# A change to a kernel

A Trainium2 kernel in raw Bass. Each change is traced through the code before it is run; then its result is given, and at the end why.

## The inputs

From the reference program:

~~~python
D_MODEL = 1024
BATCH = 1
SEQ = 512
DEPTH = 2
N_EVEN = (DEPTH + 1) // 2
N_ODD = DEPTH // 2
HG_HEADS = 4
HG_DK = 128
HG_DV = 128
HG_WIDTH = HG_HEADS * HG_DK
HG_CHUNK = 32
CV_CH = D_MODEL - HG_HEADS * HG_DV
CV_K = 31
IN_COLS = 4 * HG_WIDTH + 2 * CV_CH
POOL_WINDOWS = (2, 4, 8, 16)
POOL_GROUPS = len(POOL_WINDOWS)
POOL_CH = D_MODEL // POOL_GROUPS
MEM_LEN = 256
XA_HEADS = 4
XA_DH = D_MODEL // XA_HEADS
D_FF = -(-(8 * D_MODEL) // (3 * 256)) * 256
ALPHA = (2 * DEPTH) ** 0.25
BETA = (8 * DEPTH) ** -0.25
LN_EPS = 1e-5
RMS_EPS = 1e-6
N_A_LAYERS = DEPTH // 2
N_B_LAYERS = DEPTH - N_A_LAYERS
GLA_HEADS = 4
GLA_KEY_DIM = D_MODEL // 2
GLA_VAL_DIM = D_MODEL
GLA_HK = GLA_KEY_DIM // GLA_HEADS
GLA_HV = GLA_VAL_DIM // GLA_HEADS
GLA_GATE_RANK = 16
GLA_GATE_NORM = 16.0
GLA_CHUNK = 64
A_PROJ = 2 * GLA_KEY_DIM + 2 * GLA_VAL_DIM + GLA_GATE_RANK
SWA_HEAD_DIM = 64
SWA_Q_HEADS = D_MODEL // SWA_HEAD_DIM
SWA_GROUP = 8
SWA_KV_HEADS = SWA_Q_HEADS // SWA_GROUP
def setup_inputs(seed=0):
    out = dict(first_inputs(seed))
    for name, value in second_inputs(seed + 1).items():
        if name != "x":
            out[name + "_2"] = value
    return out
def setup_inputs(seed=0):
    import zlib
    import numpy as np
    out = dict(_drawn_inputs(seed))
    spreads = {}
    factors = {'lb_param': 4.502,
     'mem_ln_g': 8.0,
     'mem_ln_b': 3.469,
     'hg_norm_g': 8.0,
     'cv_b': 5.804,
     'cv_ln_g': 8.0,
     'cv_ln_b': 8.0,
     'pool_scale': 6.3,
     'a_onorm_2': 4.872,
     'kv_norm_2': 8.0,
     'b_sinks_2': 35.172,
     'ln_mlp_2': 3.784,
     'ln_final_2': 7.449}
    for name, (base, spread) in spreads.items():
        noise = np.random.default_rng([zlib.crc32(name.encode()), seed]).standard_normal(out[name].shape)
        drawn = base * np.exp(spread * noise) if base else spread * noise
        out[name] = __import__('jax').numpy.asarray(drawn.astype(out[name].dtype))
    for name, factor in factors.items():
        out[name] = (out[name] * factor).astype(out[name].dtype)
    return out
~~~

## The kernel

This version passes the check below. Parts that the changes do not touch are left out, as marked.

~~~python
import math
from contextlib import ExitStack
import numpy as np
import concourse.bass as bass
from concourse import mybir
F32 = mybir.dt.float32
F32R = mybir.dt.float32r
U32 = mybir.dt.uint32
ACT = mybir.ActivationFunctionType
ALU = mybir.AluOpType
AX = mybir.AxisListType
D, T, P = 1024, 512, 128
# ... lines 13 to 22 left out
LN_EPS, RMS_EPS = 1e-5, 1e-6
# ... lines 24 to 81 left out
FILL = {}
def side(n):
    return (n + (n > UNITS["skv"])) % 2
def plan_banks():
    used, full = [0] * 8, [0] * 8
    def fill(key, bank, unit=None):
        FILL[key] = (bank, used[bank], 0, unit, full[bank] + 1, 0)
        used[bank] += 1
        full[bank] += unit is None
    def loop(trips, units_per_trip, fills):
        per = [sum(f[1] == b for f in fills) for b in range(8)]
        per_full = [sum(f[1] == b and f[2] is None for f in fills) for b in range(8)]
        u, v = list(used), list(full)
        for key, b, unit in fills:
            FILL[key] = (b, u[b], per[b], unit, v[b] + 1, per_full[b] if unit is None else units_per_trip)
            u[b] += 1
            v[b] += unit is None
# ... lines 99 to 108 left out
    def token_pair(stage, p, tiles):
        n = UNITS[stage] + 2 * p + 1
        for t in range(tiles):
            fill((stage, p, t), t if tiles == TT else 2 * (n % 2) + t, n if t == tiles - 1 else None)
# ... lines 113 to 130 left out
    def recurrence():
        def unit(j):
# ... lines 133 to 141 left out
        unit(0)
        for h in range(HEADS):
# ... lines 144 to 146 left out
            unit(2 * h + 1)
            if h + 1 < HEADS:
                open_head(h + 1)
                unit(2 * h + 2)
# ... lines 151 to 160 left out
        def step(h):
            if h < HEADS:
                fill((name, "s", h, 0), 4)
                fill((name, "s", h, 1), 5)
            if h >= 2:
                for d in range(2):
                    fill((name, "o", h - 2, d), 2 * (h % 2) + d)
            if 1 <= h <= HEADS:
                fill((name, "pT", h - 1, 0), 6)
                fill((name, "pT", h - 1, 1), 7)
# ... lines 171 to 211 left out
    norm("memn")
# ... lines 213 to 258 left out
    fill(("skv", 0, 0), 4)
    fill(("skv", 0, 1), 5, UNITS["skv"])
    norm("r2", False)
    pair("sq", 0)
    fill(("svT", 0), 4)
    for it in range(SWA_ITEMS + 2):
        swa(it)
    for j in range(1, 4):
        pair("so", j)
    norm("r3", False)
    chunks("mlp1", False)
    norm("fin", False, behind_downs=True)
LOOP_TRIPS = {True: (FFN_CHUNKS - 1) // 2, False: (MLP_CHUNKS - 2) // 2}
FILLER = {"mixn0": "mk1a", "xan0": "mk1b", "ffnn0": "mv1a", "mixn1": "mv1b"}
SUMMED = 2
POOL_TILES = 4 * KT
# ... lines 275 to 280 stand in the diff
plan_banks()
def slot(c):
    return (c + sum(s < c for s in SPARE)) % 2
def at(i, per, c):
    return c if i is None else i * per + c
class Tally:
    def __init__(self, eng, sem):
        self.eng, self.sem, self.n, self.i, self.per = eng, sem, 0, None, 0
    def step(self, ins):
        ins.then_inc(self.sem, 1)
        self.n += 1
        return self.n
    def wait(self, n=None):
        self.eng.wait_ge(self.sem, at(self.i, self.per, self.n if n is None else n))
    def enter(self, i, per):
        self.i, self.per, self.start = i, per, self.n
# ... lines 297 to 303 left out
    def next(self, name, k=1):
        self.n[name] = self.n.get(name, 0) + k
        self.eng.wait_ge(self.sems[name], self.n[name])
    def skip(self, name, k):
        self.n[name] = self.n.get(name, 0) + k
SIGNALS = [
# ... lines 310 to 314 left out
    "mean_ready",
    "var_ready",
    "rstd_ready",
    "zn_ready",
# ... lines 319 to 334 left out
def build(nc, x, mem, params, consts, table, w_gk2, sinks, w, out):
    scratch = nc.dram_tensor("rel_scratch", [16, P, 384], F32, kind="Internal").ap()
    with ExitStack() as ctx:
        def sb(stack, name, shape, dt=F32):
            return stack.enter_context(nc.sbuf_tensor(name, shape, dt))
        def new_sem(name):
            return ctx.enter_context(nc.semaphore(name))
# ... lines 342 to 353 left out
        act_steps, dve_steps, out_stored = new_sem("act_steps"), new_sem("dve_steps"), new_sem("out_stored")
# ... lines 355 to 390 left out
        rstd = sb(ctx, "rstd", [P, T])
# ... lines 392 to 484 left out
        def bank(key):
            return banks[FILL[key][0]]
        def wait_full(eng, key, i=None):
            b, _, _, unit, n, per = FILL[key]
            if unit is None:
                eng.wait_ge(bank_full[b], at(i, per, n))
            else:
                eng.wait_ge(unit_used, at(i, per, unit + 1))
        def wait_free(eng, key, i=None):
# ... lines 494 to 496 left out
        def wait_drained(eng, key, i=None):
            b, n, per = FILL[key][:3]
            eng.wait_ge(bank_free[b], at(i, per, n + 1))
        def free(ins, key):
            ins.then_inc(bank_free[FILL[key][0]], 1)
# ... lines 502 to 505 left out
        def pair_keys(stage, n=4):
# ... lines 507 to 513 left out
        def _(sp):
# ... lines 515 to 517 left out
            for k in range(2):
                a = slice(k * half // 2, (k + 1) * half // 2)
# ... lines 520 to 539 left out
        def _(pool):
# ... lines 541 to 569 left out
            for g in range(8):
                heads = slice(2 * g, 2 * g + 2)
# ... lines 572 to 579 left out
        def _(pe):
# ... lines 581 to 587 left out
            def full(ins, key):
                b, _, _, unit, _, _ = FILL[key]
                ins.then_inc(bank_full[b] if unit is None else unit_used, 1)
# ... lines 591 to 621 left out
            def token_half(stage, p, half, src, tiles):
                c = UNITS[stage] + 2 * p + half
                pe.wait_ge(w_lo_ready, c + 1)
                for t in range(tiles):
# ... lines 626 to 657 left out
            def layer_norm_sums(name, x_at, wait_tile, tiles=KT, all_tiles=False):
# ... lines 659 to 712 left out
            def recurrence():
                def unit(j):
# ... lines 715 to 876 left out
                def step(h):
                    if h < HEADS:
                        wait_drained(pe, (f"xq{l}", h, 1))
                        for g in range(2):
                            key = (name, "s", h, g)
                            wait_free(pe, key)
                            for t in range(2):
                                for d in range(2):
                                    f = 2 * h + d
                                    last = mm(bank(key)[:, t * MEM:(t + 1) * MEM],
                                              qf[:, f, (2 * g + t) * P:(2 * g + t + 1) * P], keys[l][:, f, :], d == 0, d == 1)
                            full(last, key)
                    if h >= 2:
                        g = h - 2
                        if g == 0:
                            seen.next("values_lo", MT)
                        if h >= HEADS:
                            out_tiles(l, range(2 * (h - HEADS), 2 * (h - HEADS) + 2))
                        for mt in range(MT):
                            wait_drained(pe, (name, "pT", g, mt))
                        for d in range(2):
                            key = (name, "o", g, d)
                            wait_free(pe, key)
                            for mt in range(MT):
                                v = g * 2 * P + d * P
                                last = mm3(bank(key)[:, :], (values_hi[mt][:, v:v + P],
                                                             values_lo[l][:, mt * D + v:mt * D + v + P]),
                                           (pT[:, g % 2, mt, :], pTl[:, g % 2, mt, :]), mt == 0, mt == 1)
                            full(last, key)
                    if 1 <= h <= HEADS:
                        g = h - 1
                        seen.next("p_ready")
                        for mt in range(MT):
                            key = (name, "pT", g, mt)
                            wait_free(pe, key)
                            for t in range(TT):
                                last = pe.transpose(bank(key)[:, t * P:(t + 1) * P],
                                                    pr[:, g % 2, t, mt * P:(mt + 1) * P], ident[:, :])
                            full(last, key)
# ... lines 916 to 973 left out
            for key, src in ((("memn", "mean"), sum_x), (("memn", "sq"), sq[:, 0, :])):
# ... lines 975 to 989 left out
            def mixed(j, tiles, ready=None):
                c = UNITS["mixo"] + j
                if tiles[0] == 0:
# ... lines 993 to 995 left out
                for k in tiles:
# ... lines 997 to 1014 left out
            def pool_values(g):
# ... lines 1016 to 1020 left out
                for k in range(2):
                    tile_ready(2 * g + k)
                    h, l_ = xtile(2 * g + k)
                    for half in range(2):
                        key = ("pool", "z", g, half)
                        for s in range(2):
                            a = slice((2 * half + s) * P, (2 * half + s + 1) * P)
# ... lines 1028 to 1092 left out
            for t in range(TT):
                last = mm(bank(("r0", "tok"))[:, t:t + 1], rstd[:, t * P:(t + 1) * P], ident[:, 0:1], True, True)
# ... lines 1095 to 1098 left out
            for h in range(HEADS):
                r = slice(32 * h, 32 * h + 32)
# ... lines 1101 to 1131 left out
            def swa(it):
# ... lines 1133 to 1136 left out
                if it < SWA_ITEMS:
# ... lines 1138 to 1143 left out
                    for n in range(2):
# ... lines 1145 to 1147 left out
                        for j in range(2):
                            r = slice(64 * j, 64 * j + 64)
# ... lines 1150 to 1155 left out
                for m, tiles in SO_TILES.get(it, ()):
                    half_unit("so", 0, m, tiles, xtile, head_ready)
# ... lines 1158 to 1188 left out
            def half_unit(stage, j, m, tiles, src, ready=None):
                c = UNITS[stage] + j
                if tiles[0] == 0:
                    pe.wait_ge(w_lo_ready, c + 1)
                    wait_free(pe, (stage, j, m))
                for k in tiles:
# ... lines 1195 to 1204 left out
            def values_inside(k):
                sums_r2(k)
                if k == KT - 1:
                    wait_drained(pe, ("skv", 0, 1))
                    wait_free(pe, ("svT", 0))
                    for t in range(TT):
                        a = slice(t * P, (t + 1) * P)
# ... lines 1212 to 1225 left out
        def _(act):
            seen = Seen(act, sem)
            steps = Tally(act, act_steps)
            def give(ins, name):
                ins.then_inc(sem[name], 1)
            def split_hi(c, i=None, per=0, ahead=0):
# ... lines 1232 to 1240 left out
                if i is None and c - 1 in SPARE:
                    act.wait_ge(unit_used, c - 2)
                elif c >= 2:
                    act.wait_ge(unit_used, at(i, per, c - 1 - ahead))
                act.activation(w_hi[:, slot(c), :], w_raw[:, c % 2, :], ACT.Copy).then_inc(w_hi_ready, 1)
            def drain(key, dst, src, func=ACT.Copy, i=None, **kw):
                wait_full(act, key, i)
                free(act.activation(dst, src, func, **kw), key)
# ... lines 1249 to 1255 left out
            def high(k, src, scale=None, dst=None):
                kw = {} if scale is None else {"scale": scale}
                give(act.activation((xh if dst is None else dst)[:, k, :], src, ACT.Copy, **kw), "x_hi")
            def square(k, src):
                if k == 2 or k >= 4:
                    seen.next("sq_used")
                give(act.activation(sq[:, k % 2, :], src, ACT.Square), "sq_ready")
            def root_mean_square(key, n):
                wait_full(act, key)
                free(act.activation(rstd[:, :], bank(key)[:, :], ACT.Ln, scale=1.0 / n, bias=eps[:, :]), key)
                wait_drained(act, key)
                give(act.activation(rstd[:, :], rstd[:, :], ACT.Exp, scale=-0.5), "rstd_ready")
            def inverse_root(dst, name):
                steps.step(act.activation(dst, dst, ACT.Ln))
                steps.wait()
                give(act.activation(dst, dst, ACT.Exp, scale=-0.5), name)
            def mean_stats(name, n, count=T, split=None):
                if split:
                    split_hi(split)
                key = (name, "mean")
# ... lines 1276 to 1292 stand in the diff
                def copy_out(j):
                    if stage[:2] == "mk":
                        f = 4 * "ab".index(stage[3]) + 2 * j
                        drain_pair(stage, j, lambda m: mk1[:, f + m, :], MEM)
                    else:
                        f = 512 * "ab".index(stage[3])
                        for t in range(MT * j):
                            drain((stage, 0, t), mv1[:, t * D + f:t * D + f + T], bank((stage, 0, t))[:, :])
                if stage and not between:
                    split_hi(n + 3)
                for k in range(KT):
                    if between:
                        between(k, copy_out)
                    elif stage:
                        if k == 2:
                            copy_out(0)
                    seen.next("zn_ready")
                    give(act.activation(xs[:, k, :], xs[:, k, :], ACT.Identity, scale=col(f"{param}_g{l}", k),
                                        bias=col(f"{param}_b{l}", k)), "xn_ready")
                    then(k)
# ... lines 1313 to 1386 left out
            def recurrence():
                def prepare(h):
# ... lines 1389 to 1394 left out
                    give(act.activation(henb[:, :], hb[:, h, :], ACT.Exp, scale=-1.0), "eb_ready")
# ... lines 1396 to 1407 left out
                def scaled_rows(h):
# ... lines 1409 to 1411 left out
                    for t in range(TT):
                        a = slice(t * P, (t + 1) * P)
                        last = act.activation(mean[:, a], bank(key)[:, a], ACT.Square, accum_out=rsum[:, h % 2, t:t + 1])
                    steps.step(last)
                    steps.wait()
                    steps.step(act.activation(r, rsum[:, h % 2, :], ACT.Ln, scale=1.0 / P, bias=eps[:, :]))
                    steps.wait()
                    steps.step(act.activation(r, r, ACT.Exp, scale=-0.5))
                    steps.wait()
                    for t in range(TT):
                        a = slice(t * P, (t + 1) * P)
                        last = act.activation(rstd[:, a], bank(key)[:, a], ACT.Copy, scale=rinv[:, h % 2, t:t + 1])
                    free(last, key)
# ... lines 1425 to 1427 left out
                def conv_squares(tiles):
                    for k in tiles:
# ... lines 1430 to 1452 left out
            def gated_attention(last_values):
                def prepare(h):
# ... lines 1455 to 1459 left out
                    give(act.activation(geb[:, :], gb[:, h, :], ACT.Exp, scale=1.0 / 16.0), "eb_ready")
                    give(act.activation(genb[:, :], gb[:, h, :], ACT.Exp, scale=-1.0 / 16.0), "eb_ready")
                def scaled_rows(h, half):
# ... lines 1463 to 1465 left out
                    for s in range(2):
                        t = 2 * half + s
                        last = act.activation(osq[:, s, :], bank(key)[:, s * 2 * P:(s + 1) * 2 * P], ACT.Square,
                                              accum_out=rsum[:, h % 2, t:t + 1])
                    steps.step(last)
                    steps.wait()
                    steps.step(act.activation(r, rsum[:, h % 2, 2 * half:2 * half + 2], ACT.Ln, scale=1.0 / (2 * P), bias=eps[:, :]))
                    steps.wait()
                    steps.step(act.activation(r, r, ACT.Exp, scale=-0.5))
                    steps.wait()
                    for s in range(2):
                        t = 2 * half + s
                        last = act.activation(osc[:, t, :], bank(key)[:, s * 2 * P:(s + 1) * 2 * P], ACT.Copy,
                                              scale=rinv[:, h % 2, t:t + 1])
                    free(last, key)
# ... lines 1481 to 1504 left out
            def cross_attention(l):
                name = f"xa{l}"
                def step(h):
                    if h >= 2:
                        for mt in range(MT):
                            key = (name, "pT", h - 2, mt)
                            wait_full(act, key)
                            give(act.activation(pT[:, h % 2, mt, :], bank(key)[:, :], ACT.Copy), "pT_hi")
                    if h < MT:
                        if h == 0:
                            wait_drained(act, ("mv1b", 0, 1) if l else ("mv0", 1, 1))
                        give(act.activation(values_hi[h][:, :], values[l][:, h * D:(h + 1) * D], ACT.Copy), "values_hi")
                    if h < HEADS:
                        seen.next("rowmax_ready")
                        for t in range(TT):
                            key = (name, "s", h, t // 2)
                            last = act.activation(pr[:, h % 2, t, :], bank(key)[:, (t % 2) * MEM:(t % 2 + 1) * MEM], ACT.Exp,
                                                  bias=rmax[:, h % 2, t:t + 1], accum_out=rsum[:, h % 2, t:t + 1])
                            if t % 2:
                                free(last, key)
                    if h >= 2:
                        for d in range(2):
                            key = (name, "o", h - 2, d)
                            wait_full(act, key)
                            high(2 * (h - 2) + d, bank(key)[:, :])
                return step
            for k in range(2):
                a = slice(k * UNIT // 4, (k + 1) * UNIT // 4)
# ... lines 1533 to 1555 left out
            give(act.activation(mv[:, :], mk[:, :, :].rearrange("p k t -> p (k t)"), ACT.Square), "memsq_ready")
            for j in range(2):
                split_hi(UNITS["f"] + j + 1)
                for m in range(2):
# ... lines 1560 to 1564 left out
                    free(act.activation(hk[:, h, :], bank(key)[:, :], ACT.Sigmoid, scale=-1.0), key)
                    steps.wait()
                    steps.step(act.activation(hb[:, h, :], hb[:, h, :], ACT.Identity, scale=lb1[:, h:h + 1], bias=lb0[:, h:h + 1]))
                    wait_drained(act, key)
                    act.activation(hk[:, h, :], hk[:, h, :], ACT.Copy, scale=lb1[:, h:h + 1])
# ... lines 1570 to 1575 left out
            mean_stats("memn", D, MEM)
# ... lines 1577 to 1579 left out
            for k in range(KT):
                seen.next("memz_ready") if k == 0 else None
                last = act.activation(mk[:, k, :], mk[:, k, :], ACT.Identity, scale=col("mem_g", k), bias=col("mem_b", k))
            steps.step(last)
            steps.wait()
            give(act.activation(memh[:, :, :].rearrange("p k t -> p (k t)"), mk[:, :, :].rearrange("p k t -> p (k t)"), ACT.Copy), "memn_ready")
            drain_pair("q", 1, lambda m: hq[:, 2 + m, :])
            steps.wait()
# ... lines 1588 to 1596 left out
            for k in range(4):
                seen.next("zn_ready")
                steps.step(act.activation(cacc[:, k, :], cacc[:, k, :], ACT.Silu, scale=col("cv_g", k), bias=col("cv_lb", k)))
                steps.wait()
# ... lines 1601 to 1603 left out
            for l in range(2):
# ... lines 1605 to 1607 left out
                queries_ahead(lambda j: j and split_hi(UNITS[f"xq{l}"] + j + 1),
                              lambda j: drain_pair(f"xq{l}", j, lambda m: qf[:, 2 * j + m, :], scale=0.0625),
# ... lines 1610 to 1616 left out
                if l == 0:
# ... lines 1618 to 1624 left out
                    def scaled(k):
                        seen.next("tile_ready")
                        give(act.activation(xs[:, k, :], xs[:, k, :], ACT.Copy, scale=ALPHA), "scaled")
# ... lines 1628 to 1652 left out
            def first_rms(k):
                own_xn()
                high(k, xs[:, k, :], col("mix2_g0", k))
                if k == KT - 3:
                    split_hi(UNITS["gq"] + 1, ahead=1)
# ... lines 1658 to 1664 left out
            for h in range(HEADS):
# ... lines 1666 to 1671 left out
                steps.wait()
                steps.step(act.activation(t, t, ACT.Exp, scale=-1.0))
                steps.wait()
# ... lines 1675 to 1684 left out
            def gated_values_out(p):
                for t in range(TT):
                    key = ("gv", p, t)
                    drain(key, gv[:, t, p * T:(p + 1) * T], bank(key)[:, :], scale=rtok[:, t:t + 1])
# ... lines 1689 to 1704 left out
            def swa(it):
# ... lines 1706 to 1710 left out
                if it < SWA_ITEMS:
                    hp, nn = it // 2, it % 2
                    for j in range(2):
                        wait_drained(act, ("swa", "s", it, j))
                        for n in range(2):
                            lo = P if 2 * nn + n == 0 else 0
                            s_ = mh[:, it % 2, j, n * 256 + lo:(n + 1) * 256]
                            act.activation(s_, s_, ACT.Exp, scale=-1.0, bias=rmax[:, it % 2, 2 * j + n:2 * j + n + 1],
# ... lines 1719 to 1741 left out
        def _(dve):
# ... lines 1743 to 1745 left out
            def give(ins, name):
                ins.then_inc(sem[name], 1)
                made[name] = made.get(name, 0) + 1
            def own(name):
                dve.wait_ge(sem[name], made[name])
            def split_lo(c, i=None, per=0):
# ... lines 1752 to 1754 left out
                if c in SPARE:
                    dve.tensor_tensor(spare_lo[:, :], w_raw[:, c % 2, :], spare_hi[:, :].bitcast(F32), ALU.subtract)\
                       .then_inc(w_lo_ready, 1)
                    return
                dve.tensor_tensor(w_lo[:, slot(c), :], w_raw[:, c % 2, :], w_hi[:, slot(c), :].bitcast(F32), ALU.subtract)\
                   .then_inc(w_lo_ready, 1)
            def split_low_rank():
                c = UNITS["glr"]
                dve.wait_ge(w_hi_ready, c + 1)
                dve.tensor_tensor(glr_lo[:, :], w_raw[:, c % 2, 0:KT * P], glr_hi[:, :].bitcast(F32), ALU.subtract)\
                   .then_inc(w_lo_ready, 1)
            def rest(k, src, gain=None, hi=None, lo=None):
                h, l = (xh if hi is None else hi)[:, k, :].bitcast(F32), (xl if lo is None else lo)[:, k, :]
                seen.next("x_hi")
                if gain is None:
                    return dve.tensor_tensor(l, src, h, ALU.subtract)
                return dve.scalar_tensor_tensor(l, src, gain, h, ALU.mult, ALU.subtract)
            def add_to_sum_x(k, x_at):
                if k > 1:
                    dve.wait_ge(dve_steps, sum_step[0])
                sum_step[0] = steps.step(dve.tensor_tensor(sum_x[:, :], x_at(0) if k == 1 else sum_x[:, :], x_at(k), ALU.add))
            def add_to_sum_q(k, tiles=KT, late=SUMMED):
# ... lines 1777 to 1779 left out
                give(dve.tensor_tensor(sum_q[:, :], sq[:, 0, :] if k == 1 else sum_q[:, :], sq[:, k % 2, :], ALU.add), "sq_used")
                if k == tiles - late - 1:
                    seen.skip("sq_ready", late)
            def add_to_sums(k, has_mean, x_at, tiles=KT, late=SUMMED):
                if k == 0 or k >= tiles - late:
                    return
                if has_mean:
                    add_to_sum_x(k, x_at)
                add_to_sum_q(k, tiles, late)
# ... lines 1789 to 1803 left out
            def residual(keys, c0, n_units, has_mean, alpha=None, first=0, gain=None):
                for j in range(n_units):
                    if j >= first:
                        split_lo(c0 + j + 1)
                    for m in range(2):
                        k = 2 * j + m
                        add(k, keys[k], alpha)
# ... lines 1811 to 1815 left out
                        give(rest(k, xs[:, k, :], col(gain, k), yh, yl), "tile_ready")
            def sums_behind(k, keys, has_mean, late):
                last = KT - 1 - late
                for j in (k - 1, k) if k == last else (k - 1,):
                    if 1 <= j and k <= last:
                        wait_drained(dve, keys[j])
                        add_to_sums(j, has_mean, xs_at, late=late)
            def add(k, key, alpha=None, i=None):
                wait_full(dve, key, i)
                if alpha is None:
                    free(dve.tensor_tensor(xs[:, k, :], xs[:, k, :], bank(key)[:, :], ALU.add), key)
                else:
                    free(dve.scalar_tensor_tensor(xs[:, k, :], xs[:, k, :], alpha, bank(key)[:, :], ALU.mult, ALU.add), key)
            def variance(name, n, count=T):
                key = (name, "sq")
# ... lines 1831 to 1841 stand in the diff
                        free(dve.scalar_tensor_tensor(x_at(k), bank(key)[:, :], -1.0 / n, x_at(k), ALU.mult, ALU.add), key)
                    else:
                        centred[k] = steps.step(dve.scalar_tensor_tensor(x_at(k), bank(key)[:, :], -1.0 / n, x_at(k),
                                                                         ALU.mult, ALU.add))
# ... lines 1846 to 1852 stand in the diff
                if stage and unit + 2 in SPARE:
# ... lines 1854 to 1866 stand in the diff
                    if k + ahead < tiles:
                        centre(k + ahead)
                    if k == split_behind:
                        split_lo(unit)
                    if k and not (stage and k == 2 and unit + 2 not in SPARE):
                        then(k - 1)
                then(tiles - 1)
                if unit is not None and split_behind is None and name != "ffnn0":
                    split_lo(unit + 3 if stage else unit + 1)
            def rest_of_xs(k):
                seen.skip("xn_ready", 1)
                give(rest(k, xs[:, k, :]), "tile_ready")
            def scale_residual():
                for k in range(KT):
                    last = dve.tensor_scalar(xs[:, k, :], xs[:, k, :], ALPHA, None, ALU.mult)
                steps.step(last)
                steps.wait()
            def chunks(name, has_mean):
# ... lines 1885 to 1889 left out
                def up(tag, c, chunk, i=None):
# ... lines 1891 to 1896 left out
                    for m in range(2):
                        key = (name, tag, "u", m)
                        wait_full(dve, key, i)
                        if gate:
                            wait_drained(dve, (name, tag, "g", m), i)
                            free(dve.tensor_tensor(hid[:, m, :], sil[:, m, :], bank(key)[:, :], ALU.mult), key)
                        else:
                            free(dve.tensor_tensor(hid[:, chunk % 2, m, :], bank(key)[:, :], rstd[:, :], ALU.mult), key)
# ... lines 1905 to 1909 left out
                    for m in range(2):
                        h = hid[:, m, :] if gate else hid[:, chunk % 2, m, :]
                        dve.wait_ge(sem["hh_ready"], at(i, 4, 2 * (base + chunk) + m + 1))
                        dve.tensor_tensor(hl[:, chunk % 2, m, :], h, hh[:, chunk % 2, m, :].bitcast(F32), ALU.subtract)\
                           .then_inc(sem["h_ready"], 1)
                def down(tag, c, i=None):
                    for m in range(KT):
                        if m == 2:
                            split_lo(c + 1, i, per)
                        add(m, (name, tag, "d", m), i=i)
# ... lines 1920 to 1932 left out
                for k in range(KT):
                    add(k, keys[k])
# ... lines 1935 to 1949 left out
            def conv_taps(pair):
                done = [0, 0]
                for j in range(TAPS):
                    for m in range(2):
# ... lines 1954 to 1956 left out
                        if j == 0:
                            ins = dve.tensor_scalar(a, u, wj, col("cv_b", ct), ALU.mult, ALU.add)
                        else:
                            dve.wait_ge(dve_steps, done[m])
                            ins = dve.scalar_tensor_tensor(a, u, wj, a, ALU.mult, ALU.add)
                        if j < TAPS - 1:
                            done[m] = steps.step(ins)
                        else:
                            give(ins, "conv_ready")
# ... lines 1966 to 1971 left out
            def recurrence():
                def by_chunk(a):
                    return a.rearrange("p (c e t) -> p c e t", e=2, t=32)
                def prepare(h):
# ... lines 1976 to 1981 left out
                    steps.wait()
# ... lines 1983 to 1986 left out
                    steps.wait()
# ... lines 1988 to 1992 left out
                def masked_scores(h):
                    key = ("hg", "scores", h)
                    wait_full(dve, key)
                    free(dve.copy_predicated(sum_x[:, :].rearrange("p (t s) -> p t s", t=TT),
# ... lines 1997 to 2000 left out
                def state_steps(h):
                    for i in range(2 * TT - 1):
# ... lines 2003 to 2006 left out
                        if i == 0:
                            ins = dve.tensor_copy(to, src)
                        else:
                            ins = dve.scalar_tensor_tensor(to, hs[:, i * P:(i + 1) * P], hdec[:, h % 2, 2 * i:2 * i + 1], src,
                                                           ALU.mult, ALU.add)
                        if i >= 2 * TT - 3:
                            free(ins, key)
                            wait_drained(dve, key)
                        else:
                            steps.step(ins)
                            steps.wait()
                def normed(h):
                    key = ("hg", "oT", h)
                    wait_full(dve, key)
                    free(dve.scalar_tensor_tensor(hq[:, h, :], bank(key)[:, :], col("hg_g", h), hg[:, h, :],
# ... lines 2022 to 2051 left out
            def gated_attention():
                def prepare(h):
# ... lines 2054 to 2058 left out
                    steps.wait()
# ... lines 2060 to 2062 left out
                def state_steps(h, t):
                    for c in range(2):
# ... lines 2065 to 2071 left out
                        if i == 0:
                            free(dve.tensor_copy(to, src), key)
                        else:
                            wait_drained(dve, ("gla", "ds", h, i - 1))
                            free(dve.scalar_tensor_tensor(to, gs[:, (i % 8) * 2 * P:(i % 8 + 1) * 2 * P], hdec[:, h % 2, i:i + 1],
                                                          src, ALU.mult, ALU.add), key)
                def gated(h):
                    for d in range(2):
                        key = ("gla", "oT", h, d)
                        wait_full(dve, key)
                        free(dve.scalar_tensor_tensor(mh[:, h % 2, d, :], bank(key)[:, :], col("onorm", d), gg[:, 2 * h + d, :],
# ... lines 2083 to 2086 left out
                def masked_scores(h):
                    key = ("gla", "scores", h)
                    wait_full(dve, key)
                    free(dve.copy_predicated(sum_x[:, :].rearrange("p (t s) -> p t s", t=TT),
# ... lines 2091 to 2111 left out
            def cross_attention(l):
                name = f"xa{l}"
                def step(h, unit=None):
                    if 2 <= h < HEADS + 2:
                        for mt in range(MT):
                            key = (name, "pT", h - 2, mt)
                            seen.next("pT_hi")
                            free(dve.tensor_tensor(pTl[:, h % 2, mt, :], bank(key)[:, :], pT[:, h % 2, mt, :].bitcast(F32),
                                                   ALU.subtract), key)
                    if 1 <= h <= HEADS:
                        g = h - 1
                        wait_drained(dve, (name, "s", g, 1))
                        wait_drained(dve, (name, "s", g, 0))
                        steps.step(dve.reciprocal(rinv[:, g % 2, :], rsum[:, g % 2, :]))
                        steps.wait()
                        for t in range(TT):
                            p_ = pr[:, g % 2, t, :]
                            last = dve.tensor_scalar(p_, p_, rinv[:, g % 2, t:t + 1], None, ALU.mult)
                        give(last, "p_ready")
                    if unit is not None:
                        split_lo(unit)
                    if h < HEADS:
                        for g in range(2):
                            key = (name, "s", h, g)
                            wait_full(dve, key)
                            m = rmax[:, h % 2, 2 * g:2 * g + 2]
                            last = dve.reduce_max(m, bank(key)[:, :].rearrange("p (t n) -> p t n", t=2), AX.X)
                        steps.step(last)
                        steps.wait()
                        m = rmax[:, h % 2, :]
                        give(dve.tensor_scalar(m, m, -1.0, None, ALU.mult), "rowmax_ready")
                    if h < MT:
                        seen.next("values_hi")
                        a = slice(h * D, (h + 1) * D)
                        give(dve.tensor_tensor(values_lo[l][:, a], values[l][:, a], values_hi[h][:, :].bitcast(F32), ALU.subtract), "values_lo")
                    if h >= 3:
                        for d in range(2):
                            key = (name, "o", h - 3, d)
                            wait_full(dve, key)
                            free(rest(2 * (h - 3) + d, bank(key)[:, :]), key)
                return step
            def first_rest(a):
                return dve.tensor_tensor(w_lo[:, 0, a], w_raw[:, 0, a], w_hi[:, 0, a].bitcast(F32), ALU.subtract)
            for k in range(2):
                give(rest(k, xs[:, k, :]), "tile_ready")
                seen.next("first_hi")
                give(first_rest(slice(k * UNIT // 4, (k + 1) * UNIT // 4)), "first_lo")
# ... lines 2159 to 2161 left out
            first_rest(slice(UNIT // 2, UNIT)).then_inc(w_lo_ready, 1)
# ... lines 2163 to 2167 left out
            steps.wait()
            steps.step(dve.tensor_tensor(lbm[:, :], lbm[:, :], lbp[:, 2, :], ALU.max))
            steps.wait()
            give(dve.tensor_tensor(lbs[:, :, :], lbp, lbm[:, :].unsqueeze(1).broadcast_to([P, 3, 4]), ALU.subtract), "lbd_ready")
            seen.next("lbe_ready")
            steps.step(dve.tensor_tensor(lbm[:, :], lbs[:, 0, :], lbs[:, 1, :], ALU.add))
            steps.wait()
            steps.step(dve.tensor_tensor(lbm[:, :], lbm[:, :], lbs[:, 2, :], ALU.add))
            steps.wait()
            steps.step(dve.reciprocal(lbm[:, :], lbm[:, :]))
            steps.wait()
            steps.step(dve.tensor_tensor(lb0[:, :], lbs[:, 0, :], lbm[:, :], ALU.mult))
            steps.wait()
            give(dve.tensor_scalar(lb1[:, :], lb0[:, :], -1.0, 1.0, ALU.mult, ALU.add), "lb_ready")
            split_lo(UNITS["ag0"] + 1)
            sga = hs[:, :].rearrange("p (m t) -> p m t", m=2)
            def conv_input(stage, gates, src):
                for m in range(2):
# ... lines 2186 to 2188 left out
                    free(dve.tensor_tensor(cu[:, m, TAPS - 1:], src[:, m, :], bank(key)[:, :], ALU.mult), key)
                for m in range(2):
                    wait_drained(dve, (stage, 0, m))
            def memory_sums():
                flat = sq[:, :, :].rearrange("p a t -> p (a t)")
                dve.wait_ge(mem_loaded, 16)
                steps.step(dve.tensor_tensor(flat, mk[:, 0:4, :].rearrange("p k t -> p (k t)"),
                                             mk[:, 4:8, :].rearrange("p k t -> p (k t)"), ALU.add))
                steps.wait()
                give(dve.tensor_tensor(sum_x[:, :], sq[:, 0, :], sq[:, 1, :], ALU.add), "memsum_ready")
                seen.next("memsq_ready")
                own("memsum_ready")
                steps.step(dve.tensor_tensor(flat, mv[:, 0:4 * MEM], mv[:, 4 * MEM:], ALU.add))
                steps.wait()
                give(dve.tensor_tensor(sq[:, 0, :], sq[:, 0, :], sq[:, 1, :], ALU.add), "memsum_ready")
# ... lines 2204 to 2218 left out
            variance("memn", D, MEM)
# ... lines 2220 to 2224 left out
            seen.next("rstd_ready")
            steps.step(dve.tensor_tensor(mk[:, :, :], mk[:, :, :], mean[:, 0:MEM].unsqueeze(1).broadcast_to([P, KT, MEM]), ALU.subtract))
            steps.wait()
# ... lines 2228 to 2346 left out
            steps.wait()
            dve.wait_ge(bias_loaded, 8 * 16)
            def swa(it):
                if 1 <= it <= SWA_ITEMS:
                    g = it - 1
                    for j in range(2):
# ... lines 2353 to 2355 left out
                        steps.wait()
                        steps.step(dve.reciprocal(d_, d_))
                        steps.wait()
# ... lines 2359 to 2475 left out
~~~

## The check

Each version is built for the chip and then run in the instruction-level simulator with its race detector on. The run must end, and the outputs must be finite and agree with the reference within bounds. A version can fail by a data race, a semaphore race, a deadlock, NaN or inf, wrong values, a read of memory that it has not written, or a refusal by the build. The simulator fills memory that was never written with NaN and refuses most reads of bytes that still belong to an earlier tile.

## Change 1, to the kernel above

~~~diff
--- before.py
+++ after.py
@@ -275,6 +275,7 @@
 HG_FILLER = [("mk0", j) for j in range(4)] + [("mv0", j) for j in range(4)]
 SPARE = [UNITS["xq0"], UNITS["ffn0"], UNITS["xq1"]]
 KEEP_BUSY = 24
+HALVES = (slice(0, T // 2), slice(T // 2, T))
 SWA_ITEMS = 16
 SWA_QUERIES = range(12)
 SO_FIRST = 12
@@ -1276,17 +1277,18 @@
                 wait_full(act, key)
                 if name == "memn":
                     act.activation(mean[:, 0:count], bank(key)[:, 0:count], ACT.Copy, scale=1.0 / n)
-                mean_square = act.activation(rstd[:, 0:count], bank(key)[:, 0:count], ACT.Square, scale=1.0 / n)
                 if name == "memn":
-                    free(mean_square, key)
+                    free(act.activation(rstd[:, 0:count], bank(key)[:, 0:count], ACT.Square, scale=1.0 / n), key)
                 else:
-                    give(mean_square, "mean_ready")
+                    for a in HALVES:
+                        give(act.activation(rstd[:, a], bank(key)[:, a], ACT.Square, scale=1.0 / n), "mean_ready")
                 if name in FILLER and UNITS[FILLER[name]] + 2 in SPARE:
                     split_hi(UNITS[FILLER[name]] + 2)
                 if name == "xan1":
                     split_hi(UNITS["ffn1"] + 1)
-                seen.next("var_ready")
-                inverse_root(rstd[:, 0:count], "rstd_ready")
+                for a in (slice(0, count),) if name == "memn" else HALVES:
+                    seen.next("var_ready")
+                    inverse_root(rstd[:, a], "rstd_ready")
             def rms_stats(name):
                 root_mean_square((name, "sq"), D)
             def apply_norm(param, l, then, n, stage=None, between=None):
@@ -1831,11 +1833,24 @@
                 wait_full(dve, key)
                 if name == "memn":
                     wait_drained(dve, (name, "mean"))
-                r = rstd[:, 0:count]
-                free(dve.scalar_tensor_tensor(r, bank(key)[:, 0:count], 1.0 / n, r, ALU.mult, ALU.subtract), key)
-                wait_drained(dve, key)
-                give(dve.tensor_scalar(r, r, 0.0, LN_EPS, ALU.max, ALU.add), "var_ready")
-            def normalise(name, n, x_at, tiles, then, unit=None, stage=None, split_behind=None, ahead=4):
+                if name == "memn":
+                    r = rstd[:, 0:count]
+                    free(dve.scalar_tensor_tensor(r, bank(key)[:, 0:count], 1.0 / n, r, ALU.mult, ALU.subtract), key)
+                    wait_drained(dve, key)
+                    give(dve.tensor_scalar(r, r, 0.0, LN_EPS, ALU.max, ALU.add), "var_ready")
+                    return
+                for a in HALVES:
+                    seen.next("mean_ready")
+                    r = rstd[:, a]
+                    ins = dve.scalar_tensor_tensor(r, bank(key)[:, a], 1.0 / n, r, ALU.mult, ALU.subtract)
+                    if a is HALVES[0]:
+                        steps.step(ins)
+                        steps.wait()
+                    else:
+                        free(ins, key)
+                        wait_drained(dve, key)
+                    give(dve.tensor_scalar(r, r, 0.0, LN_EPS, ALU.max, ALU.add), "var_ready")
+            def normalise(name, n, x_at, tiles, then, unit=None, stage=None, split_behind=None, ahead=2):
                 centred = {}
                 def centre(k):
                     if k == tiles - 1:
@@ -1846,7 +1861,7 @@
                 key = (name, "mean")
                 if stage:
                     split_lo(unit + 1)
-                seen.next("mean_ready")
+                wait_full(dve, key)
                 if split_behind is None:
                     centre(0)
                 variance(name, n)
@@ -1854,13 +1869,18 @@
                     split_lo(unit + 2)
                 for k in range(0 if split_behind else 1, ahead):
                     centre(k)
-                seen.next("rstd_ready")
                 for k in range(tiles):
                     if k == tiles - 1:
                         wait_drained(dve, key)
                     else:
                         steps.wait(centred[k])
-                    give(dve.tensor_tensor(x_at(k), x_at(k), rstd[:, :], ALU.mult), "zn_ready")
+                    if k == 0:
+                        seen.next("rstd_ready")
+                        dve.tensor_tensor(x_at(0)[:, HALVES[0]], x_at(0)[:, HALVES[0]], rstd[:, HALVES[0]], ALU.mult)
+                        seen.next("rstd_ready")
+                        give(dve.tensor_tensor(x_at(0)[:, HALVES[1]], x_at(0)[:, HALVES[1]], rstd[:, HALVES[1]], ALU.mult), "zn_ready")
+                    else:
+                        give(dve.tensor_tensor(x_at(k), x_at(k), rstd[:, :], ALU.mult), "zn_ready")
                     if stage and k == 2 and unit + 2 not in SPARE:
                         split_lo(unit + 2)
                         then(1)
~~~

### Trace

1. The diff, hunk by hunk.
- Hunk 1 adds `HALVES`, two slices: 0:256 and 256:512.
- Hunk 2 (ACT, `mean_stats`): outside `memn`, the Square from the mean bank into `rstd` becomes two half instructions, each adding 1 to `mean_ready`. `inverse_root` runs per half, with two `var_ready` waits and two `rstd_ready` increments.
- Hunk 3 (DVE, `variance`): the `memn` path is kept. The others run per half, each after a `mean_ready` wait. The first half goes through `dve_steps`, and the second frees the `sq` bank. Default `ahead` goes from 4 to 2.
- Hunk 4 (DVE, `normalise`): `seen.next("mean_ready")` before `centre(0)` becomes `wait_full(dve, key)` on the mean bank.
- Hunk 5 (DVE): tile 0's multiply is split in halves, each behind one `rstd_ready` wait. The other tiles multiply whole.

2. `memn`. ACT runs `Copy` into `mean`, then Square with `free`, one `var_ready` wait over `slice(0, count)`, and one `rstd_ready`. DVE runs `variance("memn", D, MEM)`, which waits for the mean bank to drain, gives one `var_ready` and returns. The later DVE line `seen.next("rstd_ready")` takes one. The counts stay 1, 1 and 0 `mean_ready`.

3. Signal counts for one later norm, with start values M, V, R. ACT brings `mean_ready` to M+1 and M+2. DVE waits M+1, gives V+1, waits M+2, gives V+2. ACT waits V+1, gives R+1, waits V+2, gives R+2. DVE waits R+1 and R+2 at k = 0. ACT issues both Squares before its first `var_ready` wait, so no cycle arises here. The `split_hi` calls keep their place between the Squares and that wait.

4. `variance`, half 0: `scalar_tensor_tensor` reads `bank(key)[:, 0:256]` and `rstd[:, 0:256]` and writes `rstd`. `steps.step(ins)` and `steps.wait()` close the same-engine read-after-write before the `tensor_scalar`. In half 1, `free(ins, key)` and `wait_drained` do the same. One free per key remains, so `bank_free` counts hold. Only one tensor input is in PSUM. ACT's second Square writes columns 256:512 while DVE works on 0:256, so the SBUF bytes are disjoint.

5. `inverse_root` on half 0: Ln steps `act_steps`, `steps.wait()`, then Exp gives `rstd_ready`. Half 1 repeats it on other columns. DVE multiplies tile 0 by `rstd[:, 0:256]` after R+1, which ACT's half 1 does not touch.

6. Tile 0's first multiply carries no increment. Does `zn_ready` on the second cover it? VectorE's queue is strict FIFO by the Trainium skill's TensorE page, and both instructions run on it one after the other. The kernel already signals only `last` of a run in `give(last, "p_ready")`. `steps.wait(centred[0])` still precedes the multiply. ACT then takes the whole tile after one `zn_ready`. No fault is seen there.

7. `ahead=2`, tiles = 8, no `split_behind`: `centre(0)` early, `centre(1)` before the loop. At k = 0 comes `centre(2)`, at k = 3 `centre(5)`, at k = 5 `centre(7)`, which frees the mean bank. At k = 7, `wait_drained(dve, key)` finds it issued. With tiles = 4, `centre(3)` is issued at k = 1 and waited for at k = 3. Every `centred[k]` exists at its wait. With `split_behind` set, `range(0, 2)` centres 0 and 1. Any explicit `ahead` of a caller is not printed.

8. The moved wait. Before, `mean_ready` meant that ACT's only read of the mean bank had completed, and only then did `centre(0)` read that bank. Now ACT and DVE both wait on the same fill: ACT's `wait_full(act, key)` and DVE's `wait_full(dve, key)` resolve to the same `bank_full[b]` value. ACT then issues Square over columns 0:256 and 256:512 of the bank. DVE issues `centre(0)`, a `scalar_tensor_tensor` over `bank(key)[:, :]`, all 512 columns and all partitions. Does anything order the two? The first `mean_ready` wait now sits inside `variance`, which is called after `centre(0)`. No printed line lies between. Both are reads, so the bytes are not in dispute. The PSUM page of the Trainium skill, however, states that ScalarE and VectorE reading one bank and quadrant at once raise `PSUM_COLLISION`, reads against reads included. Both engines are released by one increment, so they overlap on the usual schedule.

9. Could `split_behind` avoid it? Then `centre(0)` comes after `variance`, behind both `mean_ready` waits. For calls without `split_behind`, the overlap stands. With `stage` set, DVE first runs `split_lo(unit + 1)`, which may delay it but orders nothing with ACT.

10. What else did the removed wait carry? `mean_ready` also implied that earlier ACT instructions, such as Squares reading `x_at(0)`, were complete before `centre(0)` overwrote `x_at(0)`. `add_to_sum_q` takes `sq_ready` signals on the DVE side, but lines 1777 to 1779 and the PE body of `layer_norm_sums` are left out. This stays unsettled.

11. `rstd_ready` has other users. PE reads `rstd[:, t * P:(t + 1) * P]` for `("r0", "tok")` after `root_mean_square` signals with `rstd_ready`. Lines 1028 to 1092, which hold its wait, are left out. If that wait is a cumulative count on `rstd_ready`, each earlier split norm adds one more increment and the wait would pass early. The diff changes no PE line. This is a risk, not a finding.

12. Remaining places: `mean_ready` is given and taken in pairs, and freeing the mean bank at the last `centre` still follows both Squares through `variance` or the earlier one. Operand shapes are 128 by 256 and legal.

13. Weighing: the split itself counts correctly on ACT and DVE. The printed fault is step 8, unordered ACT and DVE reads of one PSUM bank, met at the first such norm without `split_behind`. Steps 10 and 11 would, if real, be unordered accesses too. The main doubt is whether the check reports a read against a read. The forecast is a bank conflict, in the data race class.

Verdict before the run: it fails with a data race (chance of passing: 40 in 100).

### Result

The version failed with a data race.

~~~text
PsumBankConflict: PSUM bank conflict (core 0): Activation READ(bank6) and the earlier DVE READ(bank6) both use PSUM bank 6, partitions 0-31, and nothing orders them: the earlier instruction is DVE instruction #256 and engine Activation is only synchronized with DVE instructions through #254.
Prior Instruction I-9851 : DVE TensorScalarPtr wait:S[bank_full6]>=6 out=[dt.float32@cacc_set:[[2048, 128], [1, 512]]] in=[dt.float32@bank6_set:[[512, 128], [1, 512]], -0.001953125, dt.float32@cacc_set:[[2048, 128], [1, 512]]] op0=AluOpType.mult reverse0=False op1=AluOpType.add reverse1=False apply_transpose=False is_tensor_scalar_addr=False is_scalar_tensor_tensor=True is_tensor_tensor_scan=False negate_second_output=False  update:S[dve_steps]++1
Current Instruction I-7701 : ACT Activation wait:S[bank_full6]>=6 out=[dt.float32@rstd_set:[[512, 128], [1, 256]]] in=[dt.float32@bank6_set:[[512, 128], [1, 256]], 0, 0.001953125, 0] func=ActivationFunctionType.Square  update:S[mean_ready]++1
~~~

## Trying a fix

Step 8 found this fault. DVE's `centre(0)` on `cacc` and ACT's Square, which gives `mean_ready`, both wait only for `bank_full6` >= 6 and read bank6 unordered. The repair puts `centre(0)` behind `variance`'s two `mean_ready` waits; step 11's count is kept by a new `rstd_half`.

~~~diff
--- before.py
+++ after.py
@@ -317,4 +317,5 @@
     "var_ready",
     "rstd_ready",
+    "rstd_half",
     "zn_ready",
     "xn_ready",
@@ -1289,5 +1290,5 @@
                 for a in (slice(0, count),) if name == "memn" else HALVES:
                     seen.next("var_ready")
-                    inverse_root(rstd[:, a], "rstd_ready")
+                    inverse_root(rstd[:, a], "rstd_half" if a is HALVES[0] else "rstd_ready")
             def rms_stats(name):
                 root_mean_square((name, "sq"), D)
@@ -1862,11 +1863,8 @@
                 if stage:
                     split_lo(unit + 1)
-                wait_full(dve, key)
-                if split_behind is None:
-                    centre(0)
                 variance(name, n)
                 if stage and unit + 2 in SPARE:
                     split_lo(unit + 2)
-                for k in range(0 if split_behind else 1, ahead):
+                for k in range(ahead):
                     centre(k)
                 for k in range(tiles):
@@ -1876,5 +1874,5 @@
                         steps.wait(centred[k])
                     if k == 0:
-                        seen.next("rstd_ready")
+                        seen.next("rstd_half")
                         dve.tensor_tensor(x_at(0)[:, HALVES[0]], x_at(0)[:, HALVES[0]], rstd[:, HALVES[0]], ALU.mult)
                         seen.next("rstd_ready")
~~~

Every `centre` now follows both `mean_ready` waits, so ACT has finished with the mean bank and with earlier reads of tile 0. `rstd_ready` again rises once per norm, as any left-out wait on it expects. `rstd_half` is given once and taken once per split norm. The risks are that `SIGNALS` is likely, but not visibly, what creates the semaphores, and that a left-out caller of `normalise` or `variance` hides a second fault. A pass is likelier. Chance of passing: 82 in 100.

The patched version passed the check.

The run confirms that `centre(0)` behind both `mean_ready` waits cures the conflict, with the half Squares kept; nothing was run on a chip. It gives up more overlap than needed: `centre(0)` now also follows the `sq` bank's fill and both halves of `variance`. `rstd_half` guesses at left-out PE lines and takes one more semaphore. Its need is not proven.

## Why change 1 failed

The rule is on the PSUM page of the Trainium skill: two engines need an order on one bank and quadrant, reads included. Before the change `seen.next("mean_ready")` stood before `centre(0)`, and its one increment came from ACT's whole Square, the last read that ACT makes of the mean bank. With two half Squares, one such wait would leave the second unordered, so both must be waited for.

A chip would be harmed where the reads overlap (not run): the PSUM page measures `PSUM_COLLISION` for ScalarE reads with VectorE reads, status 1004, with mostly wrong data in colliding readers.

The trace in hindsight. The forecast was right, and step 8 decided it; step 9 rightly limits it to calls without `split_behind`. Step 9 says too broadly that `split_lo(unit + 1)` orders nothing with ACT: it subtracts `w_hi`, which ACT's `split_hi` writes, so it must follow that ACT instruction (its wait is in left-out lines), but no printed line makes it follow the Squares. The weighing doubted that a read against a read is reported; the message settles that it is. Step 10 rested on left-out lines; the patched version puts `centre(0)` behind both `mean_ready` waits, so it stays open for the failing one. Step 11 also rested on left-out PE lines. The patched version gives `rstd_ready` once per such norm again, so its run does not show whether the doubled count did harm. The half splits of steps 4 to 6 and `ahead=2` stand in the patched version.

To carry over. When a wait on another engine's completion is replaced by a wait on the PSUM bank's fill, check whether that other engine also accesses the bank from the same fill. ScalarE and VectorE reads of one bank and quadrant need an order, even though neither writes.
